# A change to a kernel

A Trainium2 kernel in raw Bass. Each change is traced through the code before it is run; then its result is given, and at the end why.

## The inputs

From the reference program:

~~~python
D_MODEL = 2048
BATCH = 1
SEQ = 256
DEPTH = 2
CHUNK = 64
NORM_EPS = 1e-6
MLSTM_HEADS = 4
MLSTM_DQK = 128
MLSTM_DV = 256
GATE_SOFTCAP = 15.0
RET_HEADS = 4
RET_DK = 256
RET_DV = 256
ROPE_BASE = 10000.0
GDN_QK_HEADS = 16
GDN_V_HEADS = 32
GDN_DK = 128
GDN_DV = 128
CONV_WIDTH = 4
D_FF = -(-8 * D_MODEL // (3 * 256)) * 256
MLSTM_QK_W = MLSTM_HEADS * MLSTM_DQK
MLSTM_V_W = MLSTM_HEADS * MLSTM_DV
RET_QK_W = RET_HEADS * RET_DK
RET_V_W = RET_HEADS * RET_DV
L0_SPLITS = [MLSTM_QK_W, MLSTM_QK_W, MLSTM_V_W, MLSTM_V_W, 2 * MLSTM_HEADS,
             RET_QK_W, RET_QK_W, RET_V_W, RET_V_W]
L0_IN_W = sum(L0_SPLITS)
L0_MIX_W = MLSTM_V_W + RET_V_W
GDN_QK_W = GDN_QK_HEADS * GDN_DK
GDN_V_W = GDN_V_HEADS * GDN_DV
GDN_CONV_C = 2 * GDN_QK_W + GDN_V_W
L1_SPLITS = [GDN_CONV_C, GDN_V_W, GDN_V_HEADS, GDN_V_HEADS]
L1_IN_W = sum(L1_SPLITS)
kernel_name = 'hybrid_mlstm_retention_gdn_trunk'
_drawn_inputs = setup_inputs
def setup_inputs(seed: int = 0) -> dict:
    key = jax.random.key(seed)
    ks = jax.random.split(key, 32)
    f32 = jnp.float32
    def dense(k, fan_in, fan_out):
        return jax.random.normal(k, (fan_in, fan_out), f32) * (fan_in ** -0.5)
    def gain(k, n):
        return 1.0 + 0.02 * jax.random.normal(k, (n,), f32)
    x = jax.random.normal(ks[0], (BATCH, SEQ, D_MODEL), f32)
    positions = jnp.broadcast_to(jnp.arange(SEQ, dtype=jnp.int32)[None, :], (BATCH, SEQ))
    i_bias = 0.1 * jax.random.normal(ks[1], (MLSTM_HEADS,), f32)
    f_bias = jnp.linspace(3.0, 6.0, MLSTM_HEADS, dtype=f32) + 0.1 * jax.random.normal(ks[2], (MLSTM_HEADS,), f32)
    dt = jnp.exp(jax.random.uniform(ks[3], (GDN_V_HEADS,), f32, minval=math.log(1e-3), maxval=math.log(1e-1)))
    return {
        'x': x,
        'positions': positions,
        'l0_norm_mix': gain(ks[4], D_MODEL),
        'l0_w_in': dense(ks[5], D_MODEL, L0_IN_W),
        'l0_gate_bias': jnp.concatenate([i_bias, f_bias]),
        'l0_mlstm_norm': gain(ks[6], MLSTM_V_W),
        'l0_w_out': dense(ks[7], L0_MIX_W, D_MODEL),
        'l0_norm_ffn': gain(ks[8], D_MODEL),
        'l0_w_gate': dense(ks[9], D_MODEL, D_FF),
        'l0_w_up': dense(ks[10], D_MODEL, D_FF),
        'l0_w_down': dense(ks[11], D_FF, D_MODEL),
        'l1_norm_mix': gain(ks[12], D_MODEL),
        'l1_w_in': dense(ks[13], D_MODEL, L1_IN_W),
        'l1_conv_w': jax.random.normal(ks[14], (CONV_WIDTH, GDN_CONV_C), f32) * (CONV_WIDTH ** -0.5),
        'l1_a_log': jnp.log(jax.random.uniform(ks[15], (GDN_V_HEADS,), f32, minval=1.0, maxval=16.0)),
        'l1_dt_bias': dt + jnp.log(-jnp.expm1(-dt)),
        'l1_gdn_norm': gain(ks[16], GDN_DV),
        'l1_w_out': dense(ks[17], GDN_V_W, D_MODEL),
        'l1_norm_ffn': gain(ks[18], D_MODEL),
        'l1_w_gate': dense(ks[19], D_MODEL, D_FF),
        'l1_w_up': dense(ks[20], D_MODEL, D_FF),
        'l1_w_down': dense(ks[21], D_FF, D_MODEL),
        'final_norm': gain(ks[22], D_MODEL),
    }
def setup_inputs(seed=0):
    import zlib
    import numpy as np
    out = dict(_drawn_inputs(seed))
    spreads = {}
    factors = {'l0_mlstm_norm': 6.029,
     'l0_norm_ffn': 3.506,
     'l1_norm_mix': 3.893,
     'l1_gdn_norm': 6.219,
     'l1_norm_ffn': 14.561,
     'final_norm': 8.017}
    for name, (base, spread) in spreads.items():
        noise = np.random.default_rng([zlib.crc32(name.encode()), seed]).standard_normal(out[name].shape)
        drawn = base * np.exp(spread * noise) if base else spread * noise
        out[name] = __import__('jax').numpy.asarray(drawn.astype(out[name].dtype))
    for name, factor in factors.items():
        out[name] = (out[name] * factor).astype(out[name].dtype)
    return out
~~~

## The kernel

This version passes the check below. Parts that the changes do not touch are left out, as marked.

~~~python
from contextlib import ExitStack
import numpy as np
import concourse.bass as bass
from concourse import mybir
F32 = mybir.dt.float32
F32R = mybir.dt.float32r
I32 = mybir.dt.int32
ALU = mybir.AluOpType
ACT = mybir.ActivationFunctionType
AX = mybir.AxisListType
P = 128
SEQ, D = 256, 2048
M = SEQ // P
# ... lines 14 to 16 left out
NB = 512
# ... lines 18 to 20 left out
RH, RD = 4, 256
# ... lines 22 to 24 left out
LEAF = 32
HQ, HV = QKH // ROUNDS, VH // ROUNDS
# ... lines 27 to 36 left out
HALF = P // 2
CONST_PARTS = [("ident", 128), ("upto", 128), ("after", 128), ("ones", 128), ("neg", 384),
               ("up", 128), ("decay", RH * 256), ("freq", 128),
               ("leaf_eye", LEAF * LEAF // 2), ("fold", sum(GW))]
# ... lines 41 to 46 left out
def shape_constants():
# ... lines 48 to 59 left out
    i, half = np.arange(LEAF)[None, :, None], np.arange(LEAF // 2)[None, None, :]
    parity = (np.arange(P) % LEAF // (LEAF // 2))[:, None, None]
# ... lines 62 to 83 left out
L0_STEPS = (["pos", "sincos"]
            + [f"rot{i}_{s}" for i in range(2 * M) for s in ("mul", "tr", "copy")]
            + ["gates", "tanh", "cap", "exp", "log1p", "m_tr", "m_trc"]
            + [f"r{h}_{s}" for h in range(RH) for s in ("s_psum", "s_dec", "o_psum", "o_copy")]
            + ["m0_d_psum"]
            + [t for h in range(MH) for s in MLSTM_HEAD[1:]
               for t in ([f"m{h}_{s}", f"m{h + 1}_d_psum"] if s == "num_psum" and h < MH - 1 else [f"m{h}_{s}"])]
            + ["m_sq", "m_norm"]
            + [f"mix{g}_{s}" for g in range(2) for s in ("tr", "hi", "lo")]
            + ["r_sq"] + [f"{s}{g}" if s == "r_norm" else f"mix{g}_{s}" for g in range(2, 4) for s in ("r_norm", "tr", "hi", "lo")])
# ... lines 94 to 98 left out
GATES_AT = 6
O_SLOTS = [183, 186, 189]
Z_BLOCK = 16
Z_GATED = {1: 159, 2: 164, 3: 167, 4: 173, 5: 181, 6: 189}
GDN_GATE_STEPS = ["raw", "exp", "log1p", "sums", "sums_exp", "neg"]
GATE_AT = {s: i + 1 for i, s in enumerate(GDN_GATE_STEPS)}
ROUND_AT = [20, 57, 94, 131]
ROUND_SLOTS = 43
EA_AT = lambda r, c: (1, 2)[c] if r == 0 else (-3, -2)[c]
ET_AT = lambda c: (12, 14)[c]
FIRST_SLOT = -4
K, V0, Q, V1 = range(4)
def counts(*steps):
    at = {s: i + 1 for i, s in enumerate(steps)}
    return lambda r, step: r * len(steps) + at[step]
D_AT = counts(0, 1)
TOK_AT = counts(K, V0, Q, V1)
CONV_TR_AT = lambda r, b: b + 1 if r == 0 else 3 * r + 1 + b
# ... lines 117 to 123 stand in the diff
END_ACT = counts("vn0", "s", "qs", "vn1")
END_DVE = counts("o0", "rhs1", "o1")
LEAF_CUTS = (0, 3, 6, 9, 11, 14, 17, 19, 22, 25, 28, LEAF - 1)
LEAF_STEPS = len(LEAF_CUTS) - 1
def build(nc, A, out):
    with ExitStack() as ctx:
        def sb(name, shape, dt=F32):
            return ctx.enter_context(nc.sbuf_tensor(name, shape, dt))
        def sem(name):
            return ctx.enter_context(nc.semaphore(name))
        lead_in = -(-nc.sbuf_base // 64) * 64
        sb("lead_in", [P, -lead_in % 1024 // 4])
        wraw = sb("wraw", [P, SLOTS, 2 * NB])
        whi = sb("whi", [P, SLOTS, 2 * NB], F32R)
        wlo = sb("wlo", [P, SLOTS, 2 * NB], F32R)
        x = sb("x", [P, M, D])
        xs = sb("xs", [P, M, NB])
        hT_at = nc.sbuf_base
        hT_hi = sb("hT_hi", [P, KT, SEQ], F32R)
        hT_lo = sb("hT_lo", [P, KT, SEQ], F32R)
# ... lines 144 to 162 left out
        KB = 1024
# ... lines 164 to 198 left out
        EA, T = (at(48 * KB, [P, M, HV, P]) for _ in range(2))
        ET = at(56 * KB, [P, M, HV, P])
        A_ = at(64 * KB, [P, M, HV, P])
        k_tail, qs = (at(64 * KB, [P, HV, P]) for _ in range(2))
        rhs1 = at(68 * KB, [P, HV, P])
        TT = at(72 * KB, [P, M, HV, P])
# ... lines 205 to 207 left out
        lead = at(84 * KB, [P, LEAF, LEAF])
        leaf_t = at(88 * KB, [P, LEAF // 2, LEAF])
        diag = at(90 * KB, [P, M * HV, LEAF])
        leaf_T = at(84 * KB, [P, M * HV, LEAF])
        leaf_TT = at(86 * KB, [P, M * HV, LEAF])
        Q32 = at(88 * KB, [P, M, HV, LEAF])
        Q64 = at(84 * KB, [P, M, HV, HALF])
# ... lines 215 to 229 left out
        aux = [ctx.enter_context(nc.psum_tensor(f"aux{i}", [P, 2 * NB], F32)) for i in range(2)]
# ... lines 231 to 295 left out
        lev_psum = sem("lev_psum")
        lev_copy = sem("lev_copy")
        lev_sub = sem("lev_sub")
# ... lines 299 to 317 left out
        epi_step = [[sem(f"epi_step{m}_{n}") for n in range(4)] for m in range(M)]
# ... lines 319 to 335 left out
        quarter = lambda b: slice(b * LEAF, (b + 1) * LEAF)
# ... lines 337 to 342 left out
        def _(sp):
# ... lines 344 to 350 left out
            def phase(name, n_body, lo, hi, cols, tiles=range(64)):
                upb = UPB[name]
                with sp.Fori(lo, hi) as i:
                    for b, (wt, col) in enumerate(cols(i)):
# ... lines 355 to 422 left out
        def _(pool):
# ... lines 424 to 440 left out
                    pool.wait_ge(end_psum, END_PSUM(r - 1, "o1"))
                for c in range(M):
                    pool.dma_start(ET[:, c].rearrange("p h n -> p (h n)"), sums_of(r, c)).then_inc(et_loaded, 16)
                for c in range(M):
                    pool.wait_ge(et_loaded, 16 * D_AT(r, M - 1))
                    nc.gpsimd.affine_select(ET[:, c], ET[:, c], [[0, HV], [1, P]], ALU.is_ge, NEG, base=0, channel_multiplier=-1
                                            ).then_inc(et_masked, 1)
            def gdn(r):
                pool.wait_ge(a_set, D_AT(r, 1))
                nc.gpsimd.memset(TT[:], 0.0).then_inc(tt_zero, 1)
                nc.gpsimd.memset(T[:], 0.0)
                if r == ROUNDS - 1:
                    pool.wait_ge(o_loaded[0], 16)
                    pool.wait_ge(acc_read[0], (BLOCK0["l1"] + Z_BLOCK) // 2 + 1)
                    o = o_z[0][:, :, 0:NB]
                    nc.gpsimd.tensor_tensor(o, o, zs[0][:], ALU.mult).then_inc(gated, 1)
                pool.wait_ge(leaf_set, LEAF_AT(r, "T"))
                for b in range(3):
# ... lines 459 to 465 stand in the diff
                                        of_round(5, r, 0).rearrange("p (k e) -> p k e", e=2).unsqueeze(3).to_broadcast([P, HQ, 2, P]),
                                        ALU.mult).then_inc(k_tail_set, 1)
                if r < ROUNDS - 1:
                    pool.wait_ge(lev_psum, LEVEL_PSUM(r, "TT64_1"))
                    decay_rows(r + 1)
                    decay_columns(r + 1)
                    pool.wait_ge(o_normed, r + 1)
                    pool.dma_start(o_dram[:, r * HV * GD:(r + 1) * HV * GD].rearrange("(m p) n -> p m n", p=P), o_r[:]
                                   ).then_inc(o_stored, 16)
            keep_x("out0")
            keep_x("dn0")
            pool.wait_ge(gate_step, GATE_AT["sums_exp"])
            pool.dma_start(sums_dram[:, :], sums_T[0:M * VH, 0:P]).then_inc(sums_stored, 16)
            pool.wait_ge(sums_stored, 16)
            decay_rows(0)
            decay_columns(0)
            for r in range(ROUNDS):
                gdn(r)
            keep_x("out1")
            for n in range(3):
                pool.wait_ge(acc_read[n % 2], BLOCK0["dn1"] // 2 + n // 2 + 1)
                nc.gpsimd.tensor_copy(x[:, :, n * NB:(n + 1) * NB], xs[:]).then_inc(xs_copied, 1)
        @block.tensor
        def _(pe):
            def hi_products(pair, k, hi, lo, slot, kk, first):
# ... lines 491 to 566 left out
            def transposes(src, dst, n):
                for t in range(n):
                    for m in range(M):
                        mm = nc.tensor.transpose(dst[:, t * SEQ + m * P:t * SEQ + (m + 1) * P],
                                                 src(m, t), ident)
# ... lines 572 to 603 left out
            def l0_mixer():
# ... lines 605 to 615 left out
                for dst, col in ((aux[0], QM), (aux[1], KM)):
                    mm = transposes(lambda m, t: pr[:, m, col + t * P:col + (t + 1) * P], dst, MH)
# ... lines 618 to 632 left out
                def decay_sums(h):
                    pe.wait_ge(m_rows, h + 1)
                    rows = d_rows[:, :, :].rearrange("p a b -> p (a b)")
                    nc.tensor.matmul(aux4[0][:, 0:P], C["upto"], rows[:, 0:P], start=True, stop=False)
                    nc.tensor.matmul(aux4[0][:, 0:P], C["ones"], rows[:, 5 * P:], start=False, stop=True)
                    nc.tensor.matmul(aux4[0][:, P:3 * P], C["upto"], rows[:, P:3 * P], start=True, stop=False)
                    nc.tensor.matmul(aux4[0][:, P:3 * P], C["ones"], rows[:, 3 * P:5 * P], start=False, stop=True
# ... lines 640 to 680 left out
                nc.tensor.matmul(aux4[3][:, 0:64], C["after"], la, start=True, stop=True).then_inc(gate_step, 1)
            def gdn(r, s):
                def conv_transposes(b, to):
                    pe.wait_ge(acc_read[b % 2], (BLOCK0["l1"] + 4 * r + b) // 2 + 1)
                    transposes(lambda m, t: qkv[:, m, b * NB + t * P:b * NB + (t + 1) * P], to, 4).then_inc(conv_tr, 1)
                def token_major(b, to):
                    pe.wait_ge(conv_silu, TOK_AT(r, b))
                    for m in range(M):
                        for t in range(4):
                            mm = nc.tensor.transpose(to[:, m * NB + t * P:m * NB + (t + 1) * P],
                                                     conv_out[b][:, t, tokens(m)], ident)
                    mm.then_inc(tok_tr, 1)
                def products(first, to):
                    for c in range(M):
                        for h in range(HQ):
                            mm = nc.tensor.matmul(to[:, head(HQ * c + h)], qkT[:, 4 + h, tokens(c)], qkT[:, first + h, tokens(c)],
                                                  start=True, stop=True)
                    mm.then_inc(gram, 1)
                def per_head(to, left, right):
                    for h in range(HV):
                        mm = nc.tensor.matmul(to[:, head(h)], left(h), right(h), start=True, stop=True)
                    return mm
                def per_pair(to, left):
                    for k in range(HQ):
# ... lines 705 to 714 stand in the diff
                            mm = nc.tensor.matmul(to[quarter(b), h * LEAF:(h + 1) * LEAF], A_[quarter(b + 1), c, h, quarter(b)],
                                                  TT[quarter(b + 1), c, h, quarter(b + 1)], start=True, stop=True)
                    mm.then_inc(lev_psum, 1)
                def level_t(c, to):
                    for h in range(HV):
                        for b in (0, 2):
                            nc.tensor.matmul(to[quarter(b), 256 + h * LEAF:256 + (h + 1) * LEAF], T[quarter(b), c, h, quarter(b)],
                                             Q32[quarter(b), c, h, :], start=True, stop=True)
# ... lines 723 to 732 stand in the diff
                    pe.wait_ge(gate_step, GATE_AT["sums_exp"])
                    conv_transposes(K, aux[0])
                if s == 0:
                    if r:
                        pe.wait_ge(end_dve, END_DVE(r - 1, "o1"))
                    conv_transposes(V0, aux[1])
                if s == 4:
                    if r:
                        pe.wait_ge(end_act, END_ACT(r - 1, "vn1"))
                    pe.wait_ge(conv_sum, TOK_AT(r, K))
                    token_major(K, aux[0])
                    pe.wait_ge(conv_sum, TOK_AT(r, V0))
                    products(4, aux[1])
                if s == 10:
                    pe.wait_ge(tok_copy, TOK_AT(r, K))
                    token_major(V0, aux[0])
                if s == 15:
                    pe.wait_ge(tok_copy, TOK_AT(r, V0))
                    conv_transposes(Q, aux[0])
                halves = [aux[1][:, c * NB:(c + 1) * NB] for c in range(M)]
                if s == 24:
                    pe.wait_ge(a_set, D_AT(r, 1))
                    pe.wait_ge(tt_in, r + 1)
                    level_q(0, halves[0])
                    level_q(1, halves[1])
                if s == 25:
                    pe.wait_ge(conv_sum, TOK_AT(r, Q))
                    token_major(Q, aux[0])
                    pe.wait_ge(t_in, r + 1)
                    for c in range(M):
                        pe.wait_ge(lev_copy, LEVEL_COPY(r, f"q32_{c}"))
                        level_t(c, halves[c])
                if s == 26:
                    pe.wait_ge(tok_copy, TOK_AT(r, Q))
                    products(0, aux[0])
                if s == 27:
# ... lines 769 to 781 stand in the diff
                if s == 32:
                    pe.wait_ge(lev_sub, LEVEL_SUB(r, "TT64_0"))
                    pe.wait_ge(tok_copy, TOK_AT(r, V1))
                    per_head(aux[0], lambda h: TT[:, 0, h, :], lambda h: v_tok[h // 4][:, 0, h % 4, :]).then_inc(end_psum, 1)
                vn = lambda c: lambda h: o_r[:, c, head(h)]
                if s == 33:
                    pe.wait_ge(k_tail_set, r + 1)
                    pe.wait_ge(end_act, END_ACT(r, "vn0"))
                    per_head(aux[0], lambda h: k_tail[:, h, :], vn(0)).then_inc(end_psum, 1)
                    pe.wait_ge(et_set, r + 1)
                    pe.wait_ge(lev_sub, LEVEL_SUB(r, "TT64_1"))
                    per_head(aux[1], lambda h: ET[:, 0, h, :], vn(0)).then_inc(end_psum, 1)
                if s == 34:
                    pe.wait_ge(end_act, END_ACT(r, "s"))
                    per_pair(aux[0], lambda k: qkT[:, 4 + k, tokens(1)]).then_inc(end_psum, 1)
                    pe.wait_ge(end_dve, END_DVE(r, "o0"))
                    per_pair(aux[1], lambda k: qkT[:, k, tokens(1)]).then_inc(end_psum, 1)
                if s == 35:
                    pe.wait_ge(end_dve, END_DVE(r, "rhs1"))
                    per_head(aux[0], lambda h: TT[:, 1, h, :], lambda h: rhs1[:, h, :]).then_inc(end_psum, 1)
                if s == 36:
                    pe.wait_ge(end_act, END_ACT(r, "vn1"))
                    per_head(aux[1], lambda h: ET[:, 1, h, :], vn(1)).then_inc(end_psum, 1)
            pe.wait_ge(first_in, 16 * 2)
            def x_part_split(h):
                pe.wait_ge(xlo_done if h % 2 else first_lo, h // 2 + 1)
            def first_transposes(h):
                if h == 1:
                    pe.wait_ge(x_in_late, 16)
                else:
                    pe.wait_ge(x_in[h // 2], 16)
                if h >= 4:
# ... lines 814 to 873 left out
        def _(act):
            def body(name, i, n_body, hook):
                upb = UPB[name]
                for b in range(n_body):
                    for j in range(upb):
# ... lines 879 to 883 left out
                        nc.scalar.activation(whi[:, s, :], wraw[:, s, :], ACT.Copy).then_inc(hi_done, 1)
                        hook(i, b, j)
            def gate_hi(layer):
                act.wait_ge(gw_in, 16 * (layer + 1))
                nc.scalar.activation(gw_parts[layer][:, :, 0, :], gw_raw[layer][:], ACT.Copy).then_inc(gw_hi_done, 1)
            def gates_copy(layer):
                act.wait_ge(gw_used, layer + 1)
                w = GW[layer]
                nc.scalar.activation(gates_T[layer][0:2 * w, :], aux4[2][0:2 * w, 0:SEQ], ACT.Copy).then_inc(gates_out, 1)
            def copy_out(name, n, parity, dst, func=ACT.Copy):
                act.wait_ge(unit_used, n * UPB[name] + (UNIT0[name] + UPB[name]))
                for m in range(M):
                    a = nc.scalar.activation(dst(m), acc[parity][:, m, :], func, scale=rstd[:, m:m + 1])
# ... lines 897 to 901 left out
            def squares_of(n, src):
                for m in range(M):
                    a = nc.scalar.activation(aux[1][:, m * NB:(m + 1) * NB], src(m), ACT.Square,
                                             accum_out=ssq[:, m, bass.ds(n, 1)])
                return a
            def x_hi(norm, n, turned_at):
                act.wait_ge(x_turned, n + (turned_at + 1))
                xt = turned.rearrange("p a b -> p (a b)")
                for t in range(4):
                    a = nc.scalar.activation(hT_hi[:, bass.ds(n * 4 + t, 1), :].rearrange("p a b -> p (a b)"),
                                             xt[:, t * SEQ:(t + 1) * SEQ], ACT.Copy,
                                             scale=gains[:, norm, bass.ds(n * 4 + t, 1)])
                return a
            def x_block(norm, n, src, turned_at):
                a = squares_of(n, src)
# ... lines 917 to 936 left out
            def ffn(name, after, n0):
                def f_hi(i):
                    act.wait_ge(f_turned, i + n0)
                    nc.scalar.activation(fT_hi[:, bass.ds(i * 4 - 4, 4), :].rearrange("p a b -> p (a b)"),
                                         turned.rearrange("p a b -> p (a b)"), ACT.Copy).then_inc(fhi_done, 1)
# ... lines 942 to 960 left out
            nc.scalar.activation(rms[:, 0:1], epsc[:, 0:1], ACT.Copy)
            def first_x_hi(h):
                act.wait_ge(xt_ready if h % 2 else first_tr, h // 2 + 1)
                for t in range(2):
                    a = nc.scalar.activation(hT_hi[:, 2 * h + t, :], first_xt[h][:, t * SEQ:(t + 1) * SEQ], ACT.Copy,
# ... lines 966 to 973 left out
            def head_squares(base, h, to):
                for m in range(M):
                    nc.scalar.activation(aux4[1][:, m * 256:(m + 1) * 256], pr[:, m, base + h * 256:base + (h + 1) * 256],
                                         ACT.Square, accum_out=gate_t[:, 9, to + h * 2 + m:to + h * 2 + m + 1])
# ... lines 978 to 980 left out
            def l0_mixer():
# ... lines 982 to 984 left out
                for i in range(2 * M):
                    yield
                    l0(f"rot{i}_tr")
                    dst = (qrT, krT)[i // M]
                    m = i % M
                    done(nc.scalar.activation(dst[:, :, m * P:(m + 1) * P], aux[i % 2][:, :].rearrange("p (a b) -> p a b", b=P), ACT.Copy))
# ... lines 991 to 998 left out
                nc.scalar.activation(qmT[:, :, :].rearrange("p a b -> p (a b)"), aux[0][:, :], ACT.Copy)
                done(nc.scalar.activation(kmT[:, :, :].rearrange("p a b -> p (a b)"), aux[1][:, :], ACT.Copy))
                for h in range(RH):
# ... lines 1002 to 1004 left out
                    done(nc.scalar.activation(pr[:, :, VR + h * RD:VR + (h + 1) * RD], aux4[2].rearrange("p (m n) -> p m n", m=M), ACT.Copy))
                    act.drain()
                    head_squares(VR, h, 24)
                for h in range(MH):
# ... lines 1009 to 1019 left out
                    done(nc.scalar.activation(st_sb[:], aux4[0][:, 0:3 * P], ACT.Copy))
# ... lines 1021 to 1026 left out
                for g in range(4):
# ... lines 1028 to 1033 left out
                    done(nc.scalar.activation(mixT_hi[:, 4 * g:4 * g + 4, :].rearrange("p a b -> p (a b)"), aux[g % 2][:, :], ACT.Copy))
            def pr_out(name, i, b):
                first = {"l0a": QR, "l0b": QM, "l0c": VR}[name]
                copy_out(name, i * 2 + (b - 1), (b + 1) % 2, lambda m: pr[:, m, bass.ds(i * 2 * NB + (first + (b - 1) * NB), NB)],
                         ACT.Silu if name == "l0c" and b > 6 else ACT.Copy)
# ... lines 1039 to 1079 left out
            def gdn_gates():
# ... lines 1081 to 1087 left out
                nc.scalar.activation(gate_t[:, 1, :], aux4[2][:, 0:64], ACT.Copy)
                nc.scalar.activation(gate_t[:, 9, :], aux4[2][:, 0:64], ACT.Copy, scale=-1.0)
                nc.scalar.activation(sums_T[0:M * VH, 0:P], aux4[2][0:M * VH, P:2 * P], ACT.Copy)
                nc.scalar.activation(gate_t[:, 4, :], aux4[2][:, 0:64], ACT.Exp)
                nc.scalar.activation(gate_t[:, 5, :], aux4[3][:, 0:64], ACT.Exp).then_inc(gate_step, 1)
            def gdn(r, s):
                def tap(b):
# ... lines 1095 to 1098 left out
                    for t in range(4):
                        w = conv_tile(r, b) + t
                        a = nc.scalar.activation(conv_out[b][:, t, :], conv_in(r, b)[:, t * SEQ:(t + 1) * SEQ], ACT.Copy,
# ... lines 1102 to 1106 left out
                def squares(b, to):
                    for i in range(M * HQ):
                        a = nc.scalar.activation(aux[0][:, head(i)], aux[0][:, head(i)], ACT.Square, accum_out=small(2, to + i, 1))
# ... lines 1110 to 1113 left out
                        a = nc.scalar.activation(flat(k_tok[:])[:, head(h)], o_r[:, c, head(h)], ACT.Square,
                                                 accum_out=small(6, HV * c + h, 1))
                    return a
                def row_decays(c):
                    act.wait_ge(ea_masked, D_AT(r, c))
                    for h in range(HV):
                        a = nc.scalar.activation(EA[:, c, h, :], EA[:, c, h, :], ACT.Exp, scale=-1.0, bias=of_round(1, r, c)[:, h:h + 1])
                    a.then_inc(ea_exp, 1)
                def column_decays(c):
                    act.wait_ge(et_masked, D_AT(r, c))
                    for h in range(HV):
                        a = nc.scalar.activation(ET[:, c, h, :], ET[:, c, h, :], ACT.Exp, bias=of_round(9, r, c)[:, h:h + 1])
                    a.then_inc(et_exp, 1)
                def value_rows(b):
                    act.wait_ge(tok_tr, TOK_AT(r, b))
                    for c in range(M):
                        for h in range(4):
                            n = HV * c + 4 * (b == V1) + h
# ... lines 1132 to 1142 stand in the diff
                    if s == ET_AT(c):
                        column_decays(c)
                if s == 0:
                    tap(K)
                if s == 2:
                    tap(V0)
                    silu(K)
                    if r == ROUNDS - 1:
                        act.wait_ge(conv_tr, CONV_TR_AT(r, V0))
                        load_o(0)
                if s == 5:
                    act.wait_ge(tok_tr, TOK_AT(r, K))
                    nc.scalar.activation(flat(k_tok[:]), aux[0][:, :], ACT.Copy)
                    act.drain()
                    squares(K, 0)
                if s == 6:
                    nc.scalar.activation(small(2, 8, 8), small(2, 0, 8), ACT.Sqrt, bias=epsc[:, 0:1], scale=1.0).then_inc(root_set, 1)
                if s == 7:
                    silu(V0)
                if s == 9:
                    if r:
                        act.wait_ge(o_stored, 16 * r)
                    nc.scalar.activation(flat(leaf_t[:]), C["leaf_eye"], ACT.Copy)
                if s == 10:
                    act.wait_ge(a_set, D_AT(r, 1))
                    for b in range(4):
                        a = nc.scalar.activation(diag[quarter(b), :, :],
                                                 A_[quarter(b), :, :, quarter(b)].rearrange("p c h j -> p (c h) j"), ACT.Copy)
                    a.then_inc(diag_set, 1)
                if s == 13:
                    value_rows(V0)
                if s == 17:
                    tap(Q)
                if s == 23:
                    act.wait_ge(leaf_set, LEAF_AT(r, "TT"))
                    act.wait_ge(tt_zero, r + 1)
                    for b in range(4):
                        a = nc.scalar.activation(TT[quarter(b), :, :, quarter(b)].rearrange("p c h j -> p (c h) j"),
# ... lines 1181 to 1187 stand in the diff
                    squares(Q, 24)
                if s == 27:
                    nc.scalar.activation(small(2, 32, 8), small(2, 24, 8), ACT.Sqrt, bias=epsc[:, 1:2], scale=float(GD)).then_inc(root_set, 1)
                if s == 28:
                    tap(V1)
                if s == 28 and r == ROUNDS - 1:
                    load_o(1)
                    act.wait_ge(gated, 2)
# ... lines 1196 to 1202 stand in the diff
                    act.wait_ge(et_set, r + 1)
                    value_rows(V1)
                if s == 33:
                    act.wait_ge(end_psum, END_PSUM(r, "vn0"))
                    nc.scalar.activation(o_r[:, 0, :], aux[0][:, :], ACT.Copy).then_inc(end_act, 1)
                if s == 34:
                    if not r:
                        act.wait_ge(xs_copied, 8)
                    act.wait_ge(end_psum, END_PSUM(r, "s"))
                    nc.scalar.activation(flat(St), aux[0][:, :], ACT.Copy).then_inc(end_act, 1)
                if s == 36:
                    act.wait_ge(end_psum, END_PSUM(r, "qs"))
                    for h in range(HV):
                        a = nc.scalar.activation(qs[:, h, :], aux[1][:, head(h)], ACT.Copy, scale=of_round(4, r, 1)[:, h:h + 1])
                    a.then_inc(end_act, 1)
                    act.wait_ge(end_psum, END_PSUM(r, "vn1"))
                    nc.scalar.activation(o_r[:, 1, :], aux[0][:, :], ACT.Copy).then_inc(end_act, 1)
                    act.wait_ge(end_dve, END_DVE(r, "o0"))
# ... lines 1221 to 1244 left out
            def o_split(n):
                act.wait_ge(o_tr, 2 * n + 2)
                for g in range(2):
                    t = O_AT[O_ORDER[n]] * HV + 4 * g
                    nc.scalar.activation(oT_hi[:, t:t + 4, :].rearrange("p a b -> p (a b)"), aux[g][:, :], ACT.Copy, scale=gnorm[:, 0:1]
# ... lines 1250 to 1281 left out
            for m in range(M):
# ... lines 1283 to 1288 left out
                nc.scalar.activation(x[:, m, 0:NB], x[:, m, 0:NB], ACT.Copy, scale=rstd[:, m:m + 1]).then_inc(epi_step[m][0], 1)
# ... lines 1290 to 1293 left out
        def _(dve):
            V = nc.vector
            def body(name, i, n_body, hook):
                upb = UPB[name]
                for b in range(n_body):
                    for j in range(upb):
# ... lines 1300 to 1304 left out
                        V.tensor_tensor(wlo[:, s, :], wraw[:, s, :], whi[:, s, :].bitcast(F32), ALU.subtract).then_inc(lo_done, 1)
                        hook(i, b, j)
            def gate_lo(layer):
                dve.wait_ge(gw_hi_done, layer + 1)
                V.tensor_tensor(gw_parts[layer][:, :, 1, :], gw_raw[layer][:], gw_parts[layer][:, :, 0, :].bitcast(F32), ALU.subtract
                                ).then_inc(gw_lo_done, 1)
            def turn_blocks(to, src, rows, cols):
                block = src[quarter(rows), :, :].rearrange("p m (t c) -> p m t c", c=P)[:, :, :, quarter(cols)]
                return V.transpose(to[quarter(cols), :, :].rearrange("p t (m n) -> p m t n", n=P)[:, :, :, quarter(rows)], block)
# ... lines 1314 to 1317 left out
            def x_lo(norm, n):
                dve.wait_ge(xhi_done, n + (4 * norm + 1))
                xt = turned.rearrange("p a b -> p (a b)")
                if norm < 4:
                    for t in range(4):
                        a = V.scalar_tensor_tensor(
# ... lines 1324 to 1326 left out
                            op0=ALU.mult, op1=ALU.subtract)
# ... lines 1328 to 1397 left out
            def ffn(name, after, last_x_block, n0):
# ... lines 1399 to 1417 left out
                def f_lo(i):
                    dve.wait_ge(fhi_done, i + n0)
                    V.tensor_tensor(fT_lo[:, bass.ds(i * 4 - 4, 4), :], turned,
                                    fT_hi[:, bass.ds(i * 4 - 4, 4), :].bitcast(F32), ALU.subtract).then_inc(flo_done, 1)
# ... lines 1422 to 1447 left out
            def log1p(dst, y, w):
# ... lines 1449 to 1464 left out
                V.tensor_scalar(dst, p, 2.0, None, ALU.mult)
# ... lines 1466 to 1468 left out
            def first_x_lo(h):
                dve.wait_ge(xhi_done if h % 2 else first_hi, h // 2 + 1)
                for t in range(2):
                    a = V.scalar_tensor_tensor(hT_lo[:, 2 * h + t, :], first_xt[h][:, t * SEQ:(t + 1) * SEQ],
                                               gains[:, 0, 2 * h + t:2 * h + t + 1], hT_hi[:, 2 * h + t, :].bitcast(F32),
                                               op0=ALU.mult, op1=ALU.subtract)
# ... lines 1475 to 1503 left out
            def rows(h):
                lf = [col(4, 4 * m + h, 4 * m + h + 1) for m in range(M)]
                li = [col(0, 8 * m + h, 8 * m + h + 1) for m in range(M)]
                V.tensor_scalar(d_rows[:, 0, :], C["after"], lf[0], None, ALU.mult)
                V.tensor_scalar(d_rows[:, 1, :], C["ones"], lf[1], None, ALU.mult)
                V.tensor_scalar(d_rows[:, 2, :], C["after"], lf[1], None, ALU.mult)
# ... lines 1510 to 1513 left out
            def rotate(i):
                m = i % M
                src = pr[:, m, (QR, KR)[i // M]:(QR, KR)[i // M] + 1024].rearrange("p (h n two) -> p h n two", h=RH, two=2)
                t1, t2 = src[:, :, :, 0], src[:, :, :, 1]
                cos, sin = (cs[:, k, m, :].unsqueeze(1).to_broadcast([P, RH, P]) for k in (0, 1))
                for half, (f1, f2, op) in enumerate(((cos, sin, ALU.subtract), (sin, cos, ALU.add))):
# ... lines 1520 to 1526 left out
            def l0_mixer():
# ... lines 1528 to 1578 left out
                done(V.scalar_tensor_tensor(pair(4), fg, 0.0, pair(3), op0=ALU.min, op1=ALU.subtract))
# ... lines 1580 to 1593 left out
                rows(0)
                for h in range(MH):
# ... lines 1596 to 1617 left out
                    if h < MH - 1:
                        rows(h + 1)
# ... lines 1620 to 1627 left out
                for g in range(4):
# ... lines 1629 to 1640 left out
                    done(V.tensor_tensor(flat2(mixT_lo[:, 4 * g:4 * g + 4, :]), aux[g % 2][:, :],
                                         flat2(mixT_hi[:, 4 * g:4 * g + 4, :]).bitcast(F32), ALU.subtract))
# ... lines 1643 to 1687 left out
            def gdn(r, s):
# ... lines 1689 to 1692 left out
                def conv(b):
                    dve.wait_ge(conv_tap, TOK_AT(r, b))
                    dst = conv_out[b]
                    pairs = 2 * (CW - 2) * (TOK_AT(r, b) - 1)
                    for lag in range(1, CW):
                        for t in range(4):
# ... lines 1699 to 1701 left out
                            a = V.scalar_tensor_tensor(dst[:, t, lag:], conv_in(r, b)[:, t * SEQ:(t + 1) * SEQ - lag],
                                                       conv_w[:, w, CW - 1 - lag:CW - lag], dst[:, t, lag:],
# ... lines 1704 to 1711 left out
                def system(c):
                    dve.wait_ge(gram, GRAM_AT(r, "kk"))
                    dve.wait_ge(ea_exp, D_AT(r, c))
                    for h in range(HV):
                        a = V.scalar_tensor_tensor(A_[:, c, h, :], EA[:, c, h, :], small(3, 16 + HV * c + h, 1),
# ... lines 1717 to 1719 left out
                def leaf_start():
                    dve.wait_ge(diag_set, r + 1)
                    V.transpose(lead[:].rearrange("p j i -> p (j i)"),
                                diag[:].rearrange("p k j -> p j k").unsqueeze(2).to_broadcast([P, LEAF, 2, LEAF // 2]))
                    dve.drain()
                def leaf(step):
                    first, last = LEAF_CUTS[step], LEAF_CUTS[step + 1]
                    if step:
                        dve.wait_ge(leaf_rows, LEAF_STEPS * r + step)
                    for j in range(first, last):
                        rows, cols = LEAF - 1 - j, j // 2 + 1
                        p = leaf_p[:, 0:rows * cols].rearrange("p (c i) -> p c i", c=cols)
                        below = leaf_t[:, 0:cols, j + 1:]
                        V.tensor_tensor(p, lead[:, j:j + 1, j + 1:].to_broadcast([P, cols, rows]),
                                        leaf_t[:, 0:cols, j:j + 1].to_broadcast([P, cols, rows]), ALU.mult)
                        dve.drain()
                        a = V.tensor_tensor(below, below, p, ALU.subtract)
                        if j < last - 1:
                            dve.drain()
                    a.then_inc(leaf_rows, 1)
                def leaf_end():
                    dve.wait_ge(leaf_rows, LEAF_STEPS * (r + 1))
# ... lines 1742 to 1748 stand in the diff
                    V.tensor_scalar(TT[quarter(0), c, :, quarter(1)], src[quarter(0), 1], -1.0, None, ALU.mult)
                    V.tensor_scalar(TT[quarter(2), c, :, quarter(3)], src[quarter(2), 1], -1.0, None, ALU.mult)
                    V.tensor_scalar(T[quarter(1), c, :, quarter(0)], src[quarter(1), 0], -1.0, None, ALU.mult).then_inc(lev_sub, 1)
                if s == 0:
                    conv(K)
                if s == 2:
                    conv(V0)
                if s == 6:
                    dve.wait_ge(root_set, ROOT_AT(r, "k"))
                    V.reciprocal(small(2, 16, 8), small(2, 8, 8))
                    dve.drain()
                    V.tensor_tensor(by_kv(3, 0), per_round(0), by_k(2, 16), ALU.mult)
                    V.tensor_tensor(by_kv(3, 32), per_round(7), by_k(2, 16), ALU.mult)
                    dve.drain()
                    V.tensor_tensor(by_kv(3, 16), by_kv(3, 0), by_k(2, 16), ALU.mult)
                    V.tensor_tensor(by_kv(3, 32), by_kv(3, 32), by_k(2, 16), ALU.mult)
                    dve.drain()
                    system(0)
# ... lines 1767 to 1769 left out
                    leaf_start()
                if 10 <= s <= 20:
                    leaf(s - 10)
                if s == 20:
                    leaf_end()
                if s == 22:
                    conv(Q)
                if s == 25:
                    for c in range(M):
                        level_new(c)
                if s == 26:
                    masked_kq()
                    dve.wait_ge(kq_mask, r + 1)
                    for c in range(M):
                        dve.wait_ge(et_exp, D_AT(r, c))
                        e = ET[:, c].rearrange("p (k e) n -> p k e n", e=2)
                        a = V.tensor_tensor(e, e, kqm[:, c].unsqueeze(2).to_broadcast([P, HQ, 2, P]), ALU.mult)
                    a.then_inc(et_set, 1)
# ... lines 1788 to 1798 stand in the diff
                    for cols in range(4):
                        a = turn_blocks(k_turned, qkv[:, :, 0:NB], s - 30, cols)
                    if s == 33:
                        a.then_inc(k_turns, 1)
                if s == 34:
                    dve.wait_ge(end_psum, END_PSUM(r, "o0"))
                    V.tensor_copy(o_r[:, 0, :], aux[1][:, :]).then_inc(end_dve, 1)
                if s == 35:
                    dve.wait_ge(end_psum, END_PSUM(r, "ks"))
                    for h in range(HV):
                        a = V.scalar_tensor_tensor(rhs1[:, h, :], aux[0][:, head(h)], small(3, 32 + HV + h, 1), v_tok[h // 4][:, 1, h % 4, :],
                                                   op0=ALU.mult, op1=ALU.add)
                    a.then_inc(end_dve, 1)
                if s == 36:
                    dve.wait_ge(end_psum, END_PSUM(r, "o1"))
                    V.tensor_tensor(o_r[:, 1, :], aux[1][:, :], flat(qs[:]), ALU.add).then_inc(end_dve, 1)
                if s == 37:
                    dve.wait_ge(root_set, ROOT_AT(r, "q"))
# ... lines 1817 to 1839 left out
            def o_split(n):
                for g in range(2):
                    t = O_AT[O_ORDER[n]] * HV + 4 * g
                    dve.wait_ge(o_hi, 2 * n + g + 1)
                    V.scalar_tensor_tensor(flat2(oT_lo[:, t:t + 4, :]), aux[g][:, :], gnorm[:, 0:1],
                                           flat2(oT_hi[:, t:t + 4, :]).bitcast(F32), op0=ALU.mult, op1=ALU.subtract).then_inc(o_lo, 1)
# ... lines 1846 to 1887 left out
def layout(inputs):
    arrays = {f"in_{name}": np.ascontiguousarray(inputs[name]) for name in WEIGHTS}
    gains = [np.asarray(inputs[n]).reshape(KT, P).T for n in ("l0_norm_mix", "l0_norm_ffn", "l1_norm_mix", "l1_norm_ffn")]
# ... lines 1891 to 1893 left out
    arrays["in_positions"] = np.ascontiguousarray(np.asarray(inputs["positions"]).reshape(M, P).T)
# ... lines 1895 to 1907 left out
~~~

## The check

Each version is built for the chip and then run in the instruction-level simulator with its race detector on. The run must end, and the outputs must be finite and agree with the reference within bounds. A version can fail by a data race, a semaphore race, a deadlock, NaN or inf, wrong values, a read of memory that it has not written, or a refusal by the build. The simulator fills memory that was never written with NaN and refuses most reads of bytes that still belong to an earlier tile.

## Change 1, to the kernel above

~~~diff
--- before.py
+++ after.py
@@ -117,7 +117,7 @@
 GRAM_AT = counts("kk", "kq")
 ROOT_AT = counts("k", "q")
 LEAF_AT = counts("T", "TT")
-LEVEL_PSUM = counts("q32_0", "q32_1", "T32_0", "T32_1", "q64_0", "q64_1", "TT64_0", "TT64_1")
+LEVEL_PSUM = counts("q32_0", "q32_1", "T32_0", "T32_1", "q64_0", "q64_1_TT64_0", "TT64_1")
 LEVEL_COPY = counts("q32_0", "q32_1", "q64_0", "q64_1")
 LEVEL_SUB = counts("T32_0", "T32_1", "TT64_0", "TT64_1")
 END_PSUM = counts("vn0", "s", "o0", "ks", "qs", "vn1", "o1")
@@ -459,7 +459,7 @@
                     pool.drain()
                     a = nc.gpsimd.tensor_copy(T[quarter(b), :, :, quarter(b)].rearrange("p c h j -> p (c h) j"), leaf_T[quarter(b), :, :])
                 a.then_inc(t_in, 1)
-                pool.wait_ge(lev_psum, LEVEL_PSUM(r, "q64_0"))
+                pool.wait_ge(lev_psum, LEVEL_PSUM(r, "q64_1_TT64_0"))
                 pool.wait_ge(tok_copy, TOK_AT(r, K))
                 nc.gpsimd.tensor_tensor(k_tail[:].rearrange("p (k e) n -> p k e n", e=2),
                                         k_tok[:, 0, :].rearrange("p (k n) -> p k n", n=P).unsqueeze(2).to_broadcast([P, HQ, 2, P]),
@@ -705,10 +705,6 @@
                         mm = nc.tensor.matmul(to[:, 2 * k * P:2 * (k + 1) * P], left(k), flat(St[:, 2 * k:2 * k + 2, :]),
                                               start=True, stop=True)
                     return mm
-                def quarters(to, left, right):
-                    for h in range(HV):
-                        mm = nc.tensor.matmul(to[0:HALF, h * HALF:(h + 1) * HALF], left(h), right(h), start=True, stop=True)
-                    mm.then_inc(lev_psum, 1)
                 def level_q(c, to):
                     for h in range(HV):
                         for b in (0, 2):
@@ -723,10 +719,12 @@
                         mm = nc.tensor.matmul(to[quarter(1), h * LEAF:(h + 1) * LEAF], Q32[quarter(0), c, h, :],
                                               T[quarter(0), c, h, quarter(0)], start=True, stop=True)
                     mm.then_inc(lev_psum, 1)
-                def last_q(c, to):
-                    quarters(to, lambda h: A_[HALF:, c, h, 0:HALF], lambda h: TT[HALF:, c, h, HALF:])
-                def last_tt(c, to):
-                    quarters(to, lambda h: T[0:HALF, c, h, 0:HALF], lambda h: Q64[0:HALF, c, h, :])
+                def last_q(c, h):
+                    return nc.tensor.matmul(aux[1][HALF:, c * NB + h * HALF:c * NB + (h + 1) * HALF],
+                                            A_[HALF:, c, h, 0:HALF], TT[HALF:, c, h, HALF:], start=True, stop=True)
+                def last_tt(c, h):
+                    return nc.tensor.matmul(aux[1][0:HALF, c * NB + h * HALF:c * NB + (h + 1) * HALF],
+                                            T[0:HALF, c, h, 0:HALF], Q64[0:HALF, c, h, :], start=True, stop=True)
                 def level_tt(c, to):
                     per_head(to, lambda h: T[:, c, h, :], lambda h: Q1[:, c, h, :]).then_inc(lev_psum, 1)
                 if s == -1 and r == 0:
@@ -769,13 +767,21 @@
                     pe.wait_ge(kq_mask, r + 1)
                     conv_transposes(V1, aux[0])
                 if s == 28:
-                    for c in range(M):
-                        pe.wait_ge(lev_sub, LEVEL_SUB(r, f"T32_{c}"))
-                        last_q(c, halves[c])
+                    pe.wait_ge(lev_sub, LEVEL_SUB(r, "T32_1"))
+                    for h in range(HV):
+                        mm = last_q(0, h)
+                    mm.then_inc(lev_psum, 1)
                 if s == 29:
-                    for c in range(M):
-                        pe.wait_ge(lev_copy, LEVEL_COPY(r, f"q64_{c}"))
-                        last_tt(c, halves[c])
+                    pe.wait_ge(lev_copy, LEVEL_COPY(r, "q64_0"))
+                    for h in range(HV):
+                        last_q(1, h)
+                        mm = last_tt(0, h)
+                    mm.then_inc(lev_psum, 1)
+                if s == 30:
+                    pe.wait_ge(lev_copy, LEVEL_COPY(r, "q64_1"))
+                    for h in range(HV):
+                        mm = last_tt(1, h)
+                    mm.then_inc(lev_psum, 1)
                 if s == 31:
                     pe.wait_ge(conv_sum, TOK_AT(r, V1))
                     token_major(V1, aux[0])
@@ -1132,11 +1138,15 @@
                             a = nc.scalar.activation(v_tok[int(b == V1)][:, c, h, :], aux[0][:, c * NB + h * P:c * NB + (h + 1) * P], ACT.Copy,
                                                      scale=small(3, n, 1))
                     a.then_inc(tok_copy, 1)
-                def level_copy(step, dst, rows, cols):
+                def level_copy():
                     for c in range(M):
-                        act.wait_ge(lev_psum, LEVEL_PSUM(r, f"{step}_{c}"))
-                        nc.scalar.activation(dst[0:rows, c].rearrange("p h n -> p (h n)"), aux[1][0:rows, c * NB:c * NB + cols], ACT.Copy
+                        act.wait_ge(lev_psum, LEVEL_PSUM(r, f"q32_{c}"))
+                        nc.scalar.activation(Q32[0:3 * LEAF, c].rearrange("p h n -> p (h n)"), aux[1][0:3 * LEAF, c * NB:c * NB + HV * LEAF], ACT.Copy
                                              ).then_inc(lev_copy, 1)
+                def last_copy(c, step):
+                    act.wait_ge(lev_psum, LEVEL_PSUM(r, step))
+                    nc.scalar.activation(Q64[0:HALF, c].rearrange("p h n -> p (h n)"), aux[1][HALF:, c * NB:(c + 1) * NB], ACT.Copy
+                                         ).then_inc(lev_copy, 1)
                 for c in range(M):
                     if s == EA_AT(r, c):
                         row_decays(c)
@@ -1181,7 +1191,7 @@
                                                  leaf_TT[quarter(b), :, :], ACT.Copy)
                     a.then_inc(tt_in, 1)
                 if s == 25:
-                    level_copy("q32", Q32, 3 * LEAF, HV * LEAF)
+                    level_copy()
                     silu(Q)
                 if s == 26:
                     act.wait_ge(tok_tr, TOK_AT(r, Q))
@@ -1196,7 +1206,9 @@
                     load_o(2)
                 if s == 29:
                     act.wait_ge(t_in, r + 1)
-                    level_copy("q64", Q64, HALF, HV * HALF)
+                    last_copy(0, "q64_0")
+                if s == 30:
+                    last_copy(1, "q64_1_TT64_0")
                 if s == 31:
                     silu(V1)
                 if s == 32:
@@ -1742,7 +1754,11 @@
                     V.transpose(leaf_T[:].rearrange("p k (c e) -> p c e k", e=2), leaf_t[:]).then_inc(leaf_set, 1)
                     dve.drain()
                     V.transpose(leaf_TT[:].rearrange("p k i -> p (k i)"), leaf_T[:].rearrange("p k j -> p (k j)")).then_inc(leaf_set, 1)
-                quarter_of = lambda x: x.rearrange("p (h n) -> p h n", n=HALF)
+                def last_sub(c, step):
+                    dve.wait_ge(lev_psum, LEVEL_PSUM(r, step))
+                    changed = TT[0:HALF, c, :, HALF:]
+                    V.tensor_tensor(changed, changed, aux[1][0:HALF, c * NB:(c + 1) * NB].rearrange("p (h n) -> p h n", n=HALF),
+                                    ALU.subtract).then_inc(lev_sub, 1)
                 def level_new(c):
                     dve.wait_ge(lev_psum, LEVEL_PSUM(r, f"T32_{c}"))
                     src = aux[1][:, c * NB:(c + 1) * NB].rearrange("p (e h n) -> p e h n", e=2, n=LEAF)
@@ -1788,11 +1804,9 @@
                 if s == 27:
                     conv(V1)
                 if s == 29:
-                    for c in range(M):
-                        dve.wait_ge(lev_psum, LEVEL_PSUM(r, f"TT64_{c}"))
-                        changed = TT[0:HALF, c, :, HALF:]
-                        V.tensor_tensor(changed, changed, quarter_of(aux[1][0:HALF, c * NB:(c + 1) * NB]), ALU.subtract
-                                        ).then_inc(lev_sub, 1)
+                    last_sub(0, "q64_1_TT64_0")
+                if s == 30:
+                    last_sub(1, "TT64_1")
                 if 30 <= s < 34 and r < ROUNDS - 1:
                     if s == 30:
                         dve.wait_ge(acc_read[0], (BLOCK0["l1"] + 4 * (r + 1)) // 2 + 1)
~~~

### Trace

1. The hunks, in order.
 - `LEVEL_PSUM` drops from 8 names to 7: the fifth is `q64_0`, the sixth `q64_1_TT64_0`, the seventh `TT64_1`.
 - Pool's wait before `k_tail` moves from `q64_0` (5) to `q64_1_TT64_0` (6).
 - PE: `quarters` goes. `last_q(c, h)` writes `aux[1][HALF:, ...]`, `last_tt(c, h)` writes `aux[1][0:HALF, ...]`.
 - PE slots: s 28 runs `last_q(0)`, s 29 interleaves `last_q(1)` with `last_tt(0)`, s 30 runs `last_tt(1)`.
 - ACT: `level_copy` is specialised to `Q32`. `last_copy` reads partitions 64-127 of `aux[1]` and writes `Q64[0:HALF]`, at s 29 for c=0 and s 30 for c=1.
 - DVE: `quarter_of` is replaced by an inline rearrange, and `last_sub` runs at s 29 and s 30.

2. `lev_psum` counts. Before s 28 each round gives four increments, two from `level_q` and two from `level_t`. Then s 28 gives one, s 29 one (on the last `last_tt(0, 7)`), s 30 one. That is 7 per round, equal to the name count. Round 0 reads 5, 6, 7. Round 1 reads 12, 13, 14. Round 3 ends at 28. All increments come from PE in program order, so no other increment can meet a wait.

3. Does the s 29 increment cover `last_q(1, 7)`? It sits on `last_tt(0, 7)`, issued right after it and in another tile. The Trainium skill's TensorE page states that matmuls complete in program order, even when packed in tiles. ACT's wait for 6 therefore covers both products.

4. `lev_copy` and `lev_sub`. ACT gives two increments in `level_copy`, one in `last_copy(0, ...)`, one in `last_copy(1, ...)`: four, as `LEVEL_COPY` has. DVE gives two from `level_new` and one per `last_sub`: four, as `LEVEL_SUB` has. Nothing shifts in later rounds.

5. Shapes and operands. `last_q` has a stationary operand `A_[64:128, c, h, 0:64]` and a moving `TT[64:128, c, h, 64:128]`, so K=64, M=64, N=64. The output is partitions 64-127, columns `c*512 + h*64` onward. For h=0 that is 0-63 of the bank, for h=3 192-255, for h=7 448-511. Each stays in one bank. Row start 64 and column start 64 are legal tile starts. `last_tt` is K=64 at row 0, column 0. `last_copy` moves [64, 512] to `Q64[0:64, c]`, which flattens to 8*64=512. It starts at partition 64 on the input and 0 on the output, 64 lanes each, fp32. The Vector page treats differing start quadrants of input and output as a hold, not an error; the skill gives no prohibition for ScalarE, and both starts are quadrant boundaries. The copied row 64+i lands at row i, which is where `last_tt` reads it against `T[0:64]`.

6. Do two row tiles write one bank at the same time? That is the collision the PSUM page warns of. At s 29 `last_q(1)` uses row tile 64 and bank c=1, while `last_tt(0)` uses row tile 0 and bank c=0, so the interleaved pair are in separate banks. For bank 0, `last_q(0)` at s 28 is followed by `last_tt(0)` only after `pe.wait_ge(lev_copy, LEVEL_COPY(r, "q64_0"))`, and ACT gave that after waiting for `last_q(0)`. For bank 1 the `q64_1` wait at s 30 does the same. No overlap is possible.

7. Reader against writer in PSUM. `last_copy(0)` reads bank 0 while PE is held before s 29's products. After count 6, ACT reads bank 1 partitions 64-127 and DVE reads bank 0 partitions 0-63: different banks. PE's next bank 1 write waits for ACT. PE s 30 may overlap DVE's `last_sub(0)`, again bank 1 against bank 0. The old T32 results are read by `level_new`; PE now waits for `T32_1` (both c) before s 28, which also covers bank 1 at s 29. The removed `T32_0` wait is implied.

8. After that, `aux[1]` is next written by PE at s 33, behind `LEVEL_SUB(r, "TT64_1")`; ACT's `q64_1` read was already waited for at s 30. Closed.

9. SBUF overlays. One `[P, M, HV, P]` fp32 buffer is 8 KiB. `k_tail` at 64 KB spans 4 KiB, which is `A_[:, 0]`. Its last reader is `last_q(0)`, count 5, and Pool waits for 6. `A_[:, 1]` is shared with `rhs1`, written at s 35 after `ks`, which PE issues after s 29. `Q64` (84-88 KB) covers `leaf_T` and `leaf_TT`. ACT's own read of `leaf_TT` at s 23 is covered by `tt_in`, which PE waits for at s 24 before the `lev_psum` counts that ACT waits for, and the Pool reads of `leaf_T` are covered by `act.wait_ge(t_in, r + 1)`, still ahead of `last_copy(0)`. The next round's `lead` is written by DVE, which waited for `TT64_1` at s 30, after every `Q64` read. `T` shares with `EA`; Pool waits for `TT64_1` before `decay_rows(r + 1)`, and `last_tt(1)` is the last reader.

10. `TT` accesses: `last_sub(0)` writes `TT[0:64, 0, :, 64:]`, while `last_q(1)` read `TT[64:, 1, :, 64:]`, disjoint. PE reads `TT[:, 0]` at s 32 behind `TT64_0` and `TT[:, 1]` at s 35, after the s 33 wait for `TT64_1`. The sign and formula are unchanged.

11. Can the slots deadlock? ACT s 29 needs PE s 28. PE s 29 needs ACT s 29. DVE s 29 needs PE s 29. ACT s 30 needs PE s 29, PE s 30 needs ACT s 30, DVE s 30 needs PE s 30. No wait points to a later slot, and the shape equals the former chain one slot on. Pool's later wait for 6 feeds `k_tail_set`, waited at s 33; `t_in` is incremented before it. In round 3 ACT's wait for `gated` 2 sits at s 28, whose first increment Pool makes before this wait; the second is not in Pool's printed round, and its line is left out. It lies ahead of the moved work in any case where DVE reaches slot 159 before s 29. The hook drivers are also left out, but s 30 is already used by DVE, and s 31 by PE and ACT.

12. Stale names: no printed line uses `quarters`, `quarter_of`, `"q64_1"` as a `LEVEL_PSUM` key or `"TT64_0"` as one. Pool's `"TT64_1"` key still exists. The `f"q32_{c}"` and `f"T32_{c}"` keys exist.

13. Weighing. No fault is found. The riskiest access is `last_tt(1)` writing bank 1 from row tile 0 after `last_q(1)` wrote it from row tile 64 and while ACT may read it; `pe.wait_ge(lev_copy, LEVEL_COPY(r, "q64_1"))` closes it. The remaining doubt is the partition shift of 64 in `last_copy` and the unseen hook lines. The forecast is a pass.

Verdict before the run: it passes the check (chance of passing: 87 in 100).

### Result

The version passed the check. It also gave the right result on a Trainium2 chip.

## Why change 1 passed

A near version failed with a data race:

~~~text
PsumBankConflict: PSUM bank conflict (core 0): PE WRITE(aux1) and the earlier DVE READ(aux1) both use PSUM bank 6, partitions 0-31, and nothing orders them: the earlier instruction is DVE instruction #1184 and engine PE is only synchronized with DVE instructions through #1182.
Prior Instruction I-17992 : DVE TensorTensor wait:S[lev_psum]>=6 out=[dt.float32@arena49_98_set+64:[[2048, 64], [1024, 2], [128, 4], [1, 64]]] in=[dt.float32@arena49_98_set+64:[[2048, 64], [1024, 2], [128, 4], [1, 64]], dt.float32@aux1_set:[[1024, 64], [512, 2], [1, 256]]] op=AluOpType.subtract  update:S[lev_sub]++1
[cut]
~~~

From that version to this one (the hunks that bear on the fault; 8 others are left out):

~~~diff
--- before.py
+++ after.py
@@ -726,5 +726,4 @@
                     return nc.tensor.matmul(aux[1][0:HALF, c * NB + h * HALF:c * NB + (h + 1) * HALF],
                                             T[0:HALF, c, h, 0:HALF], Q64[0:HALF, c, h, :], start=True, stop=True)
-                of_half = lambda n: [(c, 4 * n + h) for h in range(4) for c in range(M)]
                 def level_tt(c, to):
                     per_head(to, lambda h: T[:, c, h, :], lambda h: Q1[:, c, h, :]).then_inc(lev_psum, 1)
@@ -770,17 +769,17 @@
                 if s == 28:
                     pe.wait_ge(lev_sub, LEVEL_SUB(r, "T32_1"))
-                    for c, h in of_half(0):
-                        mm = last_q(c, h)
+                    for h in range(HV):
+                        mm = last_q(0, h)
                     mm.then_inc(lev_psum, 1)
                 if s == 29:
-                    pe.wait_ge(lev_copy, LEVEL_COPY(r, "q64_a"))
-                    for (c, h), (cc, hh) in zip(of_half(1), of_half(0)):
-                        last_q(c, h)
-                        mm = last_tt(cc, hh)
+                    pe.wait_ge(lev_copy, LEVEL_COPY(r, "q64_0"))
+                    for h in range(HV):
+                        last_q(1, h)
+                        mm = last_tt(0, h)
                     mm.then_inc(lev_psum, 1)
                 if s == 30:
-                    pe.wait_ge(lev_copy, LEVEL_COPY(r, "q64_b"))
-                    for c, h in of_half(1):
-                        mm = last_tt(c, h)
+                    pe.wait_ge(lev_copy, LEVEL_COPY(r, "q64_1"))
+                    for h in range(HV):
+                        mm = last_tt(1, h)
                     mm.then_inc(lev_psum, 1)
                 if s == 31:
@@ -1755,8 +1755,8 @@
                     dve.drain()
                     V.transpose(leaf_TT[:].rearrange("p k i -> p (k i)"), leaf_T[:].rearrange("p k j -> p (k j)")).then_inc(leaf_set, 1)
-                def last_sub(n, step):
+                def last_sub(c, step):
                     dve.wait_ge(lev_psum, LEVEL_PSUM(r, step))
-                    changed = TT[0:HALF, :, 4 * n:4 * n + 4, HALF:]
-                    V.tensor_tensor(changed, changed, aux[1][0:HALF, :].rearrange("p (c h n) -> p c h n", c=M, n=HALF)[:, :, 4 * n:4 * n + 4, :],
+                    changed = TT[0:HALF, c, :, HALF:]
+                    V.tensor_tensor(changed, changed, aux[1][0:HALF, c * NB:(c + 1) * NB].rearrange("p (h n) -> p h n", n=HALF),
                                     ALU.subtract).then_inc(lev_sub, 1)
                 def level_new(c):
~~~

The easiest place to break is `aux[1]` at `s == 30`. PE writes partitions 0-63 again, and only `pe.wait_ge(lev_copy, LEVEL_COPY(r, "q64_1"))` precedes it. That wait covers ACT's read, not DVE's `last_sub(0, "q64_1_TT64_0")`. What keeps it right is the bank split: `last_tt(1, h)` writes columns from `c * NB` = 512, the second bank, while `last_sub(0)` reads `aux[1][0:HALF, c * NB:(c + 1) * NB]` with c = 0, columns 0-511, the first bank. ACT's read of the second bank is ordered by the `q64_1` wait.

The near version split by heads. Its `last_sub(0, ...)` took four heads of both chunks, which the message shows as `aux1_set:[[1024, 64], [512, 2], [1, 256]]` after `lev_psum>=6`. Its `for c, h in of_half(1)` then wrote other columns of both banks behind a `lev_copy` wait alone. DVE #1184 reads bank 6, partitions 0-31, and PE is synchronized only through #1182. The PE instruction is cut off; it is likely the first `last_tt` at `s == 30`.

The rule is on the PSUM page and in the message: two engines in one bank and 32-partition quadrant need an order, even at disjoint columns.

The trace in hindsight. The forecast was right. Step 7 decided it: PE at `s == 30` "may overlap DVE's `last_sub(0)`, again bank 1 against bank 0", exactly the pair the near version lost. Step 13 ranked the ACT pair as riskiest, which is also closed by a wait, while the pair without any wait is step 7's.

One sentence of step 5 is false: the Vector page does not compare an instruction's input quadrant with its output quadrant. Its hold compares each input's start quadrant with that of the last read from the same memory, and the output's with that of the last write there. It describes Vector instructions, not the ScalarE copy, so the forecast does not rest on it. The other steps stand. Recounted: 7 `lev_psum` increments a round, values 5, 6, 7 and 12, 13, 14, ending at 28; 4 each for `lev_copy` and `lev_sub`; `Q64` 4 KiB, `A_` 8 KiB.

Step 11 rested on left-out lines for the second `gated` increment and on a guess about slot 159. The passing run settles that doubt and the ScalarE copy from partition 64 to 0, which was also right on the chip.

To carry over. When a PSUM pipeline is re-split so that PE writes the next part while another engine reads the previous one, map each part to its bank and 32-partition quadrant: parts that share one need an order after that reader, even at disjoint columns, and a wait on a different reader does not by itself give it.
